# A change to a kernel

A Trainium2 kernel in raw Bass. Each change is traced through the code before it is run; then its result is given, and at the end why.

## The inputs

From the reference program:

~~~python
D_MODEL = 1024
BATCH = 1
SEQ = 256
DEPTH = 2
DEC_BATCH = 1
DEC_SEQ = 256
PAST_LEN = 128
N_EVEN = (DEPTH + 1) // 2
N_ODD = DEPTH // 2
EPS = 1e-6
SSD_HEADS = 16
SSD_HEAD_DIM = 64
SSD_INNER = SSD_HEADS * SSD_HEAD_DIM
SSD_GROUPS = 2
SSD_HPG = SSD_HEADS // SSD_GROUPS
SSD_STATE = 128
SSD_CONV = 3
SSD_CHUNK = 128
SSD_CONV_DIM = SSD_INNER + 2 * SSD_GROUPS * SSD_STATE
MLA_HEADS = 8
MLA_Q_LORA = 256
MLA_KV_LORA = 128
MLA_NOPE = 128
MLA_ROPE = 64
MLA_V = 128
MLA_QBLOCK = 128
ROPE_THETA = 10000.0
EVEN_IN = SSD_INNER + SSD_CONV_DIM + 2 * SSD_HEADS + MLA_Q_LORA + MLA_KV_LORA + MLA_ROPE
EVEN_MIX = SSD_INNER + MLA_HEADS * MLA_V
GLA_HEADS = 4
GLA_KEY = D_MODEL // 2
GLA_VAL = D_MODEL
GLA_HK = GLA_KEY // GLA_HEADS
GLA_HV = GLA_VAL // GLA_HEADS
GLA_GATE_RANK = 16
GLA_GATE_NORM = 16.0
GLA_CHUNK = 64
ODD_IN = 2 * GLA_KEY + 2 * GLA_VAL + 2 * GLA_GATE_RANK
D_FF = 2816
FFN_CONV = 3
kernel_name = 'hybrid_ssd_mla_gla_encoder'
~~~

The reference program's inputs, by name, type and shape:

~~~text
x_prompt: float32 [1, 256, 1024]
x_sample: float32 [1, 256, 1024]
hyb_w_in: float32 [1, 1024, 3040]
ssd_conv_w: float32 [1, 3, 1536]
ssd_conv_b: float32 [1, 1536]
ssd_a_log: float32 [1, 2, 16]
ssd_dt_bias: float32 [1, 2, 16]
ssd_d: float32 [1, 16]
ssd_norm_w: float32 [1, 1024]
mla_q_norm_w: float32 [1, 256]
mla_w_qb: float32 [1, 256, 1536]
mla_kv_norm_w: float32 [1, 128]
mla_w_kvb: float32 [1, 128, 2048]
hyb_w_out: float32 [1, 2048, 1024]
gla_w_in: float32 [1, 1024, 3104]
gla_w_gk2: float32 [1, 2, 16, 512]
gla_b_gk: float32 [1, 2, 512]
gla_norm_w: float32 [1, 256]
gla_w_out: float32 [1, 1024, 1024]
ffn_w_in: float32 [2, 1024, 5632]
ffn_conv_w: float32 [2, 3, 5632]
ffn_conv_b: float32 [2, 5632]
ffn_w_out: float32 [2, 2816, 1024]
norm_w: float32 [2, 4, 1024]
~~~

## The kernel

This version passes the check below. Parts that the changes do not touch are left out, as marked.

~~~python
from contextlib import ExitStack
import concourse.bass as bass
import numpy as np
from concourse import mybir
F32, F32R = mybir.dt.float32, mybir.dt.float32r
ACT, ALU, AX = mybir.ActivationFunctionType, mybir.AluOpType, mybir.AxisListType
P = 128
D = 1024
KD = D // P
SEQ, NREQ = 256, 2
T = SEQ * NREQ
NBLK = T // P
# ... lines 13 to 15 left out
QLORA, NOPE, ROPE, MHEADS = 256, 128, 64, 8
QSCALE = float(NOPE + ROPE) ** -0.5
GLA_HEADS, CH = 4, 64
# ... lines 19 to 21 left out
FF = 2816 // P
FOUT_PARTS = (8, 7, 7)
STREAM = [("hin", 24, (KD,)), ("mla", 8, (6, 4)), ("hout", 16, (KD,)), ("fin0", 2 * FF, (KD,)), ("fout0", 24, FOUT_PARTS),
          ("gin", 25, (KD,)), ("gout", 8, (KD,)), ("fin1", 2 * FF, (KD,)), ("fout1", 24, FOUT_PARTS)]
BASE, BLOCKS, _at = {}, [], 0
for _n, _c, _k in STREAM:
    BASE[_n] = _at
    _at += _c
# ... lines 30 to 35 stand in the diff
    had, seen = {s: s - 2 * SLOTS for s in range(SLOTS)}, [0] * MORE_SLOTS
    slot, after, loads, split_at = [], [], [], {}
    for f in range(TOTAL):
        first = [lo for lo, _ in WIDE if f in (lo, lo + 1)]
        if first:
            s, last = SLOTS + f - first[0], first[0] - 4
        else:
            wide = any(lo <= f < hi for lo, hi in WIDE)
# ... lines 44 to 55 left out
GROUP = {0: 4, 1: 3, 2: 4}
OUT = {0: ("hout", 2), 1: ("fout0", 3), 2: ("gout", 1), 3: ("fout1", 3)}
# ... lines 58 to 63 stand in the diff
               ("kvn", 1), ("bgk", 8), ("glan", 2), ("fw0", 132), ("fw1", 132), ("fb0", 44), ("fb1", 44), ("eps", 1)]:
    PCOLS[_n] = _at
    _at += _c
NPARAM = _at
# ... lines 68 to 70 left out
def build_program(nc, x_in, w_stream, w_gk, params, consts, rope, glac, out):
    ctx = ExitStack()
    with ctx:
        sems = {}
        def sem(name):
            if name not in sems:
                sems[name] = ctx.enter_context(nc.semaphore(name))
            return sems[name]
        def sb(name, cols, dtype=F32, stack=ctx, parts=P):
            return stack.enter_context(nc.sbuf_tensor(name, [parts, cols], dtype))
        xres = sb("xres", KD * T)
        raw, wlo, whi = [], [], []
# ... lines 83 to 100 left out
        par = sb("par", NPARAM)
        ident = sb("ident", P)
        ones = sb("ones", SEQ)
        small = sb("small", 16)
        with ExitStack() as s:
            xw_hi = sb("xw_hi", KD * T, F32R, s)
            xw_lo = sb("xw_lo", KD * T, F32R, s)
# ... lines 108 to 117 left out
        with ExitStack() as s:
# ... lines 119 to 122 left out
            cosin = sb("cosin", 2 * T, F32, s)
# ... lines 124 to 169 left out
        with ExitStack() as s:
# ... lines 171 to 175 left out
            with ExitStack() as q:
                with ExitStack() as q2:
                    wgk = sb("wgk", 2 * 4 * P, F32, q2)
# ... lines 179 to 196 left out
                gmask = sb("gmask", T + CH, F32, q)
                tri = sb("tri", 2 * P, F32, q)
# ... lines 199 to 204 left out
        bank = [ctx.enter_context(nc.psum_tensor(f"bank{i}", [P, T], F32)) for i in range(8)]
        def ck(t, c, n=1):
            return t[:, bass.ds(c * T, n * T)]
        def ckr(t, c, r, n=1):
            return t[:].rearrange("p (c r s) -> p c r s", r=NREQ, s=SEQ)[:, c:c + n, r]
        def of_request(t, r, n=SEQ):
            return t[:, r * n:(r + 1) * n]
        def prm(name, c=0):
            return par[:, bass.ds(PCOLS[name] + c, 1)]
# ... lines 214 to 232 left out
        raw_in = [sem(f"raw_in{i}") for i in range(MORE_SLOTS)]
        w_hi, w_lo, mm = sem("w_hi"), sem("w_lo"), sem("mm_block")
# ... lines 235 to 237 left out
        def load(sp, f):
            name, u, k0, kts = BLOCKS[f]
            if f in (WIDE[0][0], WIDE[0][0] + 1):
                sp.wait_ge(sem("mla_o"), MHEADS)
            elif f in (WIDE[1][0], WIDE[1][0] + 1):
                sp.wait_ge(sem("gla_s"), 2 * GLA_HEADS)
            elif f >= SLOTS:
                sp.wait_ge(mm, AFTER[f] + 1)
            sp.dma_start(raw[SLOT[f]][:, 0:kts * P], w_stream[name][u][:, k0 * P:(k0 + kts) * P]).then_inc(
                raw_in[SLOT[f]], 16)
        def hi(act, f):
            s, n = SLOT[f], BLOCKS[f][3] * P
            act.wait_ge(raw_in[s], LOADS[f] * 16)
# ... lines 251 to 257 stand in the diff
            for f in SPLIT_AT.get(at, ()):
                hi(act, f)
        def los(pool, at):
            for f in SPLIT_AT.get(at, ()):
                lo(pool, nc.gpsimd, f)
        def three(f, out_ap, ah, al, w, start, stop):
            s = SLOT[f]
            wh, wl = whi[s][:, w * P:(w + 1) * P], wlo[s][:, w * P:(w + 1) * P]
            first = nc.tensor.matmul(out_ap, wh, ah, start=start, stop=False)
            nc.tensor.matmul(out_ap, wh, al, start=False, stop=False)
            return first, nc.tensor.matmul(out_ap, wl, ah, start=False, stop=stop)
        def product(pe, f, out_ap, a_hi, a_lo, kts=None, k0=0, w0=0, start=True, stop=True, by_chunk=None, r=None,
# ... lines 270 to 276 stand in the diff
                if r is None:
                    ah, al = ck(a_hi, k0 + k), ck(a_lo, k0 + k)
                else:
                    ah, al = ckr(a_hi, k0 + k, r)[:, 0], ckr(a_lo, k0 + k, r)[:, 0]
                first, last = three(f, out_ap, ah, al, w0 + k, start and k == 0, stop and k == kts - 1)
                if frees_last and k == 0:
                    first.then_inc(mm, 1)
                if beside and done + k + 1 in beside:
                    beside[done + k + 1]()
            if last_of_block:
                last.then_inc(mm, 1)
            return last
        def m_norm(k):
            return (k // 2) * 32 + (k % 2) * 16 + 8
        def x_norm(k):
            return ((k + 1) // 2) * 32 + ((k + 1) % 2) * 16
# ... lines 293 to 304 left out
        def pe_out(pe, k, a_of_block, first_by_chunk=None, first_beside=None, banks_free=None):
            name, per = OUT[k]
            base = BASE[name]
            for c in range(GROUPED.get(k, 0), EARLY[k]):
# ... lines 309 to 314 left out
                for b in range(per):
                    src_hi, src_lo, k0, ready = a_of_block(b)
# ... lines 317 to 322 left out
            for r in range(NREQ):
                done = 0
                for c in LATE[k]:
# ... lines 326 to 329 left out
                    for b in range(per):
                        f = base + c * per + b
                        src_hi, src_lo, k0, ready = a_of_block(b)
                        last = product(pe, f, late_bank(k, c, r), src_hi, src_lo, k0=k0, r=r,
                                       start=b == 0, stop=b == per - 1, wait=r == 0, last_of_block=r == 1, done=done,
# ... lines 335 to 361 left out
        def pe_group(pe, k, name, banks):
            base = BASE[name]
            for r in range(NREQ):
                for c in range(KD):
# ... lines 366 to 372 stand in the diff
                            last.then_inc(mm, 1)
                    if r == 0 and c == 0:
# ... lines 375 to 377 left out
        def pe_res_sums(pe, k):
            pe.wait_ge(sem("res_red"), of("res_red", k) + NREQ)
            for b in range(NBLK):
                last = nc.tensor.matmul(bank[7][:, 4 + b:5 + b], sqacc[:, b * P:(b + 1) * P], ones[:, 0:1],
# ... lines 382 to 387 left out
        def act_out(act, k, m_tile, between=None):
            name, per = OUT[k]
            base = BASE[name]
            for c in range(EARLY[k]):
# ... lines 392 to 394 left out
                act.wait_ge(mm, base + (c + 1) * per)
# ... lines 396 to 399 left out
                nc.scalar.activation(ck(m_tile, c), obank(k, c)[:], ACT.Copy,
                                     scale=prm("norm", m_norm(k) + c)).then_inc(sem("out_m"), 1)
            his(act, base + EARLY[k] * per)
            nc.scalar.activation(small[:, k + 1:k + 2], prm("eps"), ACT.Sqrt)
            def late(r):
                for i, c in enumerate(LATE[k]):
                    if r == 0:
                        act.wait_ge(sem("out_late"), of("out_late", k) + i + 1)
                    else:
                        act.wait_ge(mm, base + (c + 1) * per)
                    nc.scalar.activation(of_request(cbuf[2 + i], r), late_bank(k, c, r),
                                         ACT.Square).then_inc(sem("out_lsq"), 1)
                    nc.scalar.activation(ckr(m_tile, c, r)[:, 0], late_bank(k, c, r), ACT.Copy,
                                         scale=prm("norm", m_norm(k) + c)).then_inc(sem("out_m"), 1)
# ... lines 414 to 435 left out
        def act_res_high(act, k, r, c0, c1):
            for c in range(c0, c1):
                act.wait_ge(sem("res_x"), of("res_x", k) + r * PAIRS + c // 2 + 1)
                nc.scalar.activation(ckr(xw_hi, c, r)[:, 0], ckr(xres, c, r)[:, 0], ACT.Copy,
                                     scale=prm("norm", x_norm(k) + c)).then_inc(sem("res_hi"), 1)
# ... lines 441 to 444 left out
        def act_res_rstd(act, k, at):
            act.wait_ge(sem("res_ss"), of("res_ss", k) + 1)
            nc.scalar.activation(small[:, 12:16], bank[7][:, 4:8], ACT.Sqrt, bias=prm("eps"),
                                 scale=1.0 / D).then_inc(sem("res_sd"), 1)
# ... lines 449 to 480 left out
        def dve_res(dve, k, m_tile):
# ... lines 482 to 485 left out
            def scale(r, i):
# ... lines 487 to 493 left out
            def last(i):
# ... lines 495 to 499 left out
                dve.wait_ge(sem("res_t"), of("res_t", k) + PAIRS + i + 1)
                x = ckr(xres, 2 * i, 1, 2)
                nc.vector.tensor_tensor(x, x, at, ALU.add).then_inc(sem("res_x"), 1)
            def add(r, i):
                dve.wait_ge(sem("res_t"), of("res_t", k) + r * PAIRS + i + 1)
                x = ckr(xres, 2 * i, r, 2)
                nc.vector.tensor_tensor(x, x, ckr(m_tile, 2 * i, r, 2), ALU.add).then_inc(sem("res_x"), 1)
            reciprocals(0)
            for r in range(NREQ):
# ... lines 509 to 513 left out
                for i in range(PAIRS):
# ... lines 515 to 517 left out
                    if i < PAIRS - 1 and k < 3:
                        scale(r, i + 1)
# ... lines 520 to 524 left out
        def dve_res_low(dve, k, r, c):
            dve.wait_ge(sem("res_hi"), of("res_hi", k) + r * KD + c + 1)
            nc.vector.scalar_tensor_tensor(out=ckr(xw_lo, c, r)[:, 0], in0=ckr(xres, c, r)[:, 0],
# ... lines 528 to 534 stand in the diff
            nc.vector.tensor_tensor(wgk_r[low, :], wgk[low, :], wgk_r[low, :].bitcast(F32), ALU.subtract).then_inc(
                sem("gate_w"), 1)
        def dve_res_rstd(dve, k, sqx):
            for r in range(NREQ):
                dve.wait_ge(sem("res_sq"), of("res_sq", k) + (r + 1) * PAIRS)
                nc.vector.tensor_reduce(of_request(sqacc, r),
                                        sqx[:].rearrange("p (c r s) -> p r s c", c=KD, r=NREQ)[:, r], AX.X,
                                        ALU.add).then_inc(sem("res_red"), 1)
            dve.wait_ge(sem("res_sd"), of("res_sd", k) + 1)
            nc.vector.reciprocal(small[:, 12:16], small[:, 12:16]).then_inc(sem("res_rs"), 1)
# ... lines 545 to 579 stand in the diff
                                           scalar=prm(w, of), in1=req(dst[:])[:, :, 1:SEQ], op0=ALU.mult,
                                           op1=ALU.add).then_inc(sem(taps), 1)
            dve.wait_ge(sem(taps), 2 * count + 1)
            nc.vector.scalar_tensor_tensor(out=req(dst[:])[:, :, 0:SEQ - 1], in0=req(src[:])[:, :, 1:SEQ],
                                           scalar=prm(w, of + 2 * n), in1=req(dst[:])[:, :, 0:SEQ - 1], op0=ALU.mult,
# ... lines 585 to 598 left out
        def act_fin(act, l):
            base = BASE[f"fin{l}"]
            for t in range(FF):
                for u in range(2):
# ... lines 603 to 605 left out
                    nc.scalar.activation(cbuf[u][:], ubuf[u][:], ACT.Identity, bias=prm(f"fb{l}", u * FF + t),
                                         scale=prm(f"fw{l}", 2 * FF + u * FF + t)).then_inc(sem("fin_mid"), 1)
# ... lines 608 to 616 left out
                nc.scalar.activation(ck(g_hi, t), cbuf[3][:], ACT.Copy).then_inc(sem("fin_hi"), 1)
        def dve_fin(dve, l):
            base = BASE[f"fin{l}"]
            def low(t):
                dve.wait_ge(sem("fin_hi"), of("fin_hi", l) + t + 1)
                nc.vector.tensor_tensor(ck(g_lo, t), cbuf[3][:], ck(g_hi, t).bitcast(F32), ALU.subtract).then_inc(
                    sem("fin_lo"), 1)
            for t in range(FF):
                for u in range(2):
                    j = 2 * t + u
                    dve.wait_ge(mm, base + j + 1)
# ... lines 628 to 652 left out
        def pe_hin(pe):
            base = BASE["hin"]
            pe_start(pe, [hbank(j) for j in range(3)])
            def block(j):
                if j == 22:
                    pe.wait_ge(sem("cb_set"), NBLK)
                elif j == 23:
                    pe.wait_ge(sem("hin_u"), 22)
                elif 5 <= j <= 20:
                    pe.wait_ge(sem("hin_u"), j - 2)
                product(pe, base + j, hbank(j)[:], xw_hi, xw_lo,
                        beside={1: lambda: pe_res_sums(pe, -1), 6: lambda: pe_res_spread(pe, -1)} if j == 3 else None)
# ... lines 665 to 671 stand in the diff
            for j in range(2 * SIDE, 24):
                block(j)
# ... lines 674 to 681 left out
        def act_hin(act):
            base = BASE["hin"]
            def conv(t, ft):
                for u in range(2):
# ... lines 686 to 689 left out
                    nc.scalar.activation(cbuf[u][:], ubuf[u][:], ACT.Identity, bias=prm("cb", c),
                                         scale=prm("cw", 12 + c)).then_inc(sem("hin_mid"), 1)
# ... lines 692 to 728 left out
            for j in range(2 * Z0, 24):
                gate(j)
                i = j - TURN0
                if 0 <= i < NBLK:
                    act.wait_ge(sem("xs_T"), 2 * i + 1)
                    nc.scalar.activation(xtok[0][:, i * T:(i + 1) * T], bank[4][:],
                                         ACT.Copy).then_inc(sem("xtok_act"), 1)
# ... lines 736 to 738 left out
        def dve_hin(dve):
            base = BASE["hin"]
            for j in range(4):
                dve.wait_ge(mm, base + j + 1)
# ... lines 743 to 745 left out
            def first(u):
                dve.wait_ge(mm, base + 2 * CONV0 + u + 1)
                scaled(dve, ubuf[u][:], hbank(2 * CONV0 + u)).then_inc(sem("hin_u"), 1)
            dve_dt(dve, first)
            def conv(t, ft):
                for u in range(2):
                    c = 2 * t + u - 4
                    if c >= 2:
                        dve.wait_ge(mm, base + 2 * t + u + 1)
# ... lines 755 to 757 left out
                    c = 2 * t + u - 4
                    dve_taps(dve, ubuf[u], cbuf[u], "cw", 12, c, "hin_mid", "hin_taps", c)
# ... lines 760 to 766 stand in the diff
                dve.wait_ge(mm, base + j + 1)
                if j < 2 * Z0 + 2:
# ... lines 769 to 794 left out
        def act_dt(act):
            act.wait_ge(sem("hin_u"), 1)
            nc.scalar.activation(cbuf[2][0:64, :], mq[0:64, 0:T], ACT.Abs,
                                 bias=prm("dtb")[0:64]).then_inc(sem("dt_act"), 1)
            act.wait_ge(sem("dt_act"), 1)
            nc.scalar.activation(cbuf[2][0:64, :], cbuf[2][0:64, :], ACT.Exp, scale=-1.0).then_inc(sem("dt_act"), 1)
            nc.scalar.activation(small[0:64, 0:1], prm("alog")[0:64], ACT.Exp).then_inc(sem("dt_act"), 1)
            act.wait_ge(sem("dt_act"), 3)
            nc.scalar.activation(cbuf[3][0:64, :], cbuf[2][0:64, :], ACT.Ln,
                                 bias=ones[0:64, 0:1]).then_inc(sem("dt_act"), 1)
# ... lines 805 to 812 left out
        def sp_reach(sp, c):
# ... lines 814 to 819 left out
            for u in range(2):
                for d in range(2):
                    row, at = 32 * d + 2 * c + u, P * (1 - d)
                    to = req(reach[c % 2][u * HDIM:(u + 1) * HDIM, :])[:, :, at:at + P]
                    sp.dma_start(to, req(gt_rows[row:row + 1, :])[:, :, at:at + P].broadcast_to([HDIM, NREQ, P])).then_inc(
# ... lines 825 to 831 left out
        def dve_dt_first(dve):
            dve.wait_ge(sem("hin_u"), 1)
            nc.vector.tensor_scalar(dt_f, mq[0:64, 0:T], prm("dtb")[0:64], DT_LEAST, ALU.add, ALU.max).then_inc(
                sem("dt_dve"), 1)
        def dve_dt(dve, meanwhile):
# ... lines 837 to 864 left out
            step(nc.vector.tensor_tensor(at_lo[:], a_f, at_both[0:64, :].bitcast(F32), ALU.subtract))
            dve.wait_ge(sem("dt_act"), 5)
            step(nc.vector.tensor_tensor(u_f, cbuf[2][0:64, :], a_f, ALU.subtract))
        def dve_dt_by_token(dve):
            dve.wait_ge(sem("dt_T"), 1)
# ... lines 870 to 876 stand in the diff
            nc.scalar.activation(never_r[:], con("never", 2 * P), ACT.Copy).then_inc(sem("picks"), 1)
        def pe_dt_turn(pe):
# ... lines 879 to 1034 left out
        def act_group_deviation(act):
            for g in range(2):
                act.wait_ge(sem("ssd_ss"), g + 1)
                nc.scalar.activation(group_rstd[g][:], bank[6 + g][:], ACT.Sqrt, bias=prm("eps"),
                                     scale=2.0 / D).then_inc(sem("ssd_sd"), 1)
# ... lines 1040 to 1054 left out
        def pe_spread(pe, n, first=False):
# ... lines 1056 to 1067 left out
        def pe_ssd(pe):
# ... lines 1069 to 1107 left out
            nc.tensor.matmul(bank[6][:], ones[:, 0:P], group_rstd[0][:], start=True, stop=True).then_inc(
# ... lines 1109 to 1113 left out
        def act_mla_deviation(act):
            act.wait_ge(sem("dt_dve"), 12)
            for i, n in enumerate((P, QLORA)):
                act.wait_ge(sem("mla_ss"), i + 1)
                nc.scalar.activation(cbuf[2 + i][:], bank[6 + i][:], ACT.Sqrt, bias=prm("eps"),
                                     scale=1.0 / n).then_inc(sem("mla_sd"), 1)
        def pe_mla_squares(pe):
            pe.wait_ge(sem("mla_sq"), 3)
            sq = [ebuf[i][:] for i in range(3)]
            nc.tensor.matmul(bank[6][:], ones[:, 0:P], sq[0], start=True, stop=True).then_inc(sem("mla_ss"), 1)
            nc.tensor.matmul(bank[7][:], ones[:, 0:P], sq[1], start=True, stop=False)
            nc.tensor.matmul(bank[7][:], ones[:, 0:P], sq[2], start=False, stop=True).then_inc(sem("mla_ss"), 1)
# ... lines 1126 to 1133 left out
        def act_mla_prep(act):
            act.wait_ge(sem("mla_n"), 3)
            act.wait_ge(sem("ssd_y"), 8)
            for i in range(2):
                nc.scalar.activation(ck(qn_hi, i), ck(mq, 2 + i), ACT.Copy, scale=prm("qn", i)).then_inc(
                    sem("mla_hi"), 1)
            act.wait_ge(sem("ssd_y"), 12)
            nc.scalar.activation(ckv_hi[:], ck(mq, 1), ACT.Copy, scale=prm("kvn")).then_inc(sem("mla_hi"), 1)
        def dve_mla_low(dve):
            for i, (dst, src, w) in enumerate(((ck(qn_lo, 0), ck(qn_hi, 0), prm("qn", 0)),
                                               (ck(qn_lo, 1), ck(qn_hi, 1), prm("qn", 1)),
                                               (ckv_lo[:], ckv_hi[:], prm("kvn")))):
                dve.wait_ge(sem("mla_hi"), i + 1)
                nc.vector.scalar_tensor_tensor(out=dst, in0=ck(mq, 1 + (i + 1) % 3), scalar=w, in1=src.bitcast(F32),
                                               op0=ALU.mult, op1=ALU.subtract).then_inc(sem("mla_lo"), 1)
        def pe_mla_prep(pe):
            pe.wait_ge(sem("ssd_both"), HEADS - 1)
# ... lines 1151 to 1157 stand in the diff
                                        ALU.mult).then_inc(sem("mla_kd"), 1)
        def dve_mla_prep(dve):
# ... lines 1160 to 1162 left out
        MLA_FIRST = ("rope", "q0", "k0", "v0", "v1", "q1", "k1")
        MLA_PARTS = ("q0", "k0", "v0", "v1", "rope", "q1", "k1")
# ... lines 1165 to 1172 left out
        def pe_mla(pe):
            base = BASE["mla"]
            def made(i, e):
                return 6 * i + e
            def queries(i, u):
# ... lines 1178 to 1184 stand in the diff
                        wait=False).then_inc(sem("mla_g"), 1)
            def keys(i, u):
                if u:
                    if i:
                        pe.wait_ge(sem("mla_pT_act"), 2 * i - 1)
# ... lines 1190 to 1196 stand in the diff
                        wait=False, frees_last=u == 1).then_inc(sem("mla_g"), 1)
            def by_token(i):
                s = SLOT[base + 2 * i + 1]
                for e in range(2):
# ... lines 1201 to 1204 left out
                    for h in range(2):
# ... lines 1206 to 1208 left out
                        nc.tensor.matmul(o, ckv_hi[:, tok], whi[s][:, 2 * P:4 * P], start=True, stop=False)
                        nc.tensor.matmul(o, ckv_lo[:, tok], whi[s][:, 2 * P:4 * P], start=False, stop=False)
                        last = nc.tensor.matmul(o, ckv_hi[:, tok], wlo[s][:, 2 * P:4 * P], start=False, stop=True)
                    last.then_inc(sem("mla_g"), 1)
            def rope(i):
# ... lines 1214 to 1220 stand in the diff
                        wait=False).then_inc(sem("mla_g"), 1)
            def even_part(i):
                queries(i, 0)
                keys(i, 0)
            def odd_part(i):
                rope(i)
                queries(i, 1)
                keys(i, 1)
            def scores(n):
# ... lines 1230 to 1234 left out
                for r in range(NREQ):
                    keys_of = slice(r * SEQ, (r + 1) * SEQ)
                    for qb in range(2):
                        o = bank[2 + r][:, qb * SEQ:(qb + 1) * SEQ]
                        q = slice(r * SEQ + qb * P, r * SEQ + (qb + 1) * P)
                        first = nc.tensor.matmul(o, qh[u][:, q], kh[u][:, keys_of], start=True, stop=False)
                        if n == 0 and r == 0 and qb == 0:
                            first.then_inc(mm, 1)
# ... lines 1243 to 1367 left out
        def dve_mla(dve):
            def rope(i, u):
# ... lines 1370 to 1385 left out
            def norm(n):
# ... lines 1387 to 1435 left out
        def pe_gin(pe):
# ... lines 1437 to 1457 left out
            for t in range(G0, 12):
# ... lines 1459 to 1468 left out
                                                   ck(gqkv, 8 + half * 4 + c)[:, blk * P:(blk + 1) * P], ident[:])
                    last.then_inc(sem("v_T"), 1)
# ... lines 1471 to 1479 stand in the diff
                if t:
# ... lines 1481 to 1484 left out
                nc.scalar.activation(cbuf[0][:], bank[4][:], ACT.Abs, bias=prm("bgk", t)).then_inc(sem("gate_act"), 1)
                act.wait_ge(sem("gate_act"), 3 * t + 1)
                nc.scalar.activation(cbuf[0][:], cbuf[0][:], ACT.Exp, scale=-1.0).then_inc(sem("gate_act"), 1)
# ... lines 1488 to 1490 left out
                nc.scalar.activation(cbuf[1][:], cbuf[0][:], ACT.Ln, bias=ones[:, 0:1]).then_inc(sem("gate_act"), 1)
# ... lines 1492 to 1494 left out
            nc.scalar.activation(carry[:], carry[:], ACT.Exp, scale=GK_NORM).then_inc(sem("carry_exp"), 1)
            for n in range(4):
                act_gate_exps(act, n)
            for t in range(G0, 12):
                for u in range(2):
# ... lines 1500 to 1503 left out
                    if u == 0:
                        act.wait_ge(sem("v_T"), 2 * (t - G0) + 1)
                        nc.scalar.activation(vtok[:, (t - G0) * D:(t - G0) * D + T], bank[2][:], ACT.Copy).then_inc(
# ... lines 1507 to 1536 left out
        def dve_gin(dve):
            base = BASE["gin"]
            def part(d):
                def body(t, ft):
                    for u in range(2):
                        dve.wait_ge(mm, base + 2 * t + u + 2)
# ... lines 1543 to 1551 left out
                    nc.vector.tensor_tensor(ubuf[0][:], ubuf[0][:], cbuf[1][:], ALU.subtract).then_inc(
                        sem("gate_sub"), 1)
                    dve.wait_ge(sem("gate_sub"), t + 1)
                    nc.vector.tensor_tensor_scan(out=way(d, gl[:, bass.ds(t * T, T)]),
                                                 data0=way(d, gmask[:, d:d + T]), data1=way(d, ubuf[0][:]),
# ... lines 1557 to 1559 left out
            dve.wait_ge(mm, base + 1)
            scaled(dve, lr[:], gbank(0)).then_inc(sem("gin_u"), 1)
            dve.wait_ge(sem("gin_u"), 1)
            nc.vector.tensor_copy(lr_r[:], lr[:]).then_inc(sem("gate_lr"), 1)
            dve.wait_ge(sem("gate_lr"), 1)
# ... lines 1565 to 1572 stand in the diff
            part(1)(G0 - 1, G0 - 1)
            dve.wait_ge(sem("gate_scan"), G0)
            dve_carries(dve)
            for t in range(G0, 12):
                for u in range(2):
                    dve.wait_ge(mm, base + 2 * t + u + 2)
# ... lines 1579 to 1608 left out
        def act_gate_exps(act, n):
# ... lines 1610 to 1616 left out
            nc.scalar.activation(qt[n % 4][:], gl[:, f], ACT.Exp, scale=GK_NORM).then_inc(sem("gla_e"), 1)
            nc.scalar.activation(ek[n % 4][:], gl[:, f], ACT.Exp, scale=-GK_NORM).then_inc(sem("gla_e"), 1)
# ... lines 1619 to 1623 left out
        def dve_keys(dve, n):
# ... lines 1625 to 1633 left out
            if d == 0:
                own = kks(n)[:, :, 0:3 * step].rearrange("p r (c y) -> p r c y", y=step)[:, :, :, 0:CH]
                first, other = 0, 3
            else:
                own = kks(n)[:, :, CH:].rearrange("p r (c y) -> p r c y", y=step)[:, :, :, SEQ:]
                first, other = 1, 0
# ... lines 1640 to 1673 left out
        def pe_gla(pe):
# ... lines 1675 to 1724 left out
            def outs(hd):
# ... lines 1726 to 1732 stand in the diff
                        first, last = three(base + c, bank[c][:], ck(xw_hi, k), ck(xw_lo, k), k, k == 0, k == KD - 1)
                    if hd == GLA_HEADS - 1:
                        last.then_inc(mm, 1)
# ... lines 1736 to 1758 left out
        def act_gla(act):
            def cross_scores(hd, d):
# ... lines 1761 to 1763 left out
                for r in range(NREQ):
                    at = (2 * r + d) * SEQ + (1 - d) * P
                    nc.scalar.activation(att[hd % 2][:, at:at + P],
                                         sbank(d, r)[:, d * SEQ + (1 - d) * P:d * SEQ + (2 - d) * P],
                                         ACT.Copy, scale=QG).then_inc(sem("gla_att_b" if d else "gla_att_f"), 1)
            def outs(hd):
                for w in range(2):
                    act.wait_ge(sem("gla_o"), 2 * hd + w + 1)
                    nc.scalar.activation(ck(gqkv, 8 + 2 * hd + w), bank[5 + w][:], ACT.Copy).then_inc(
# ... lines 1773 to 1777 left out
            def deviation(hd):
                act.wait_ge(sem("gla_ss"), hd + 1)
                at = slice(hd * NBLK, (hd + 1) * NBLK)
                nc.scalar.activation(gsum[:, at], bank[7][:, at], ACT.Sqrt, bias=prm("eps"),
                                     scale=1.0 / (2 * P)).then_inc(sem("gla_sd"), 1)
            def high(hd):
                for c in (2 * hd, 2 * hd + 1):
                    act.wait_ge(sem("gla_fin"), 2 * c + 2)
                    nc.scalar.activation(ck(xw_hi, c), ck(gg, c), ACT.Copy).then_inc(sem("gla_hi"), 1)
# ... lines 1787 to 1815 left out
        def dve_gla(dve):
# ... lines 1817 to 1849 left out
            def low(hd):
                if hd == 1:
                    dve.wait_ge(sem("gla_lo"), 2)
                dve.wait_ge(sem("gla_o"), 2 * hd + 2)
                for c in (2 * hd, 2 * hd + 1):
                    dve.wait_ge(sem("gla_hi"), c + 1)
                    nc.vector.tensor_tensor(ck(xw_lo, c), ck(gg, c), ck(xw_hi, c).bitcast(F32),
                                            ALU.subtract).then_inc(sem("gla_lo"), 1)
# ... lines 1858 to 1882 left out
        def pool_gla(pool):
# ... lines 1884 to 1895 left out
            for c in range(2):
                pool.wait_ge(sem("gla_hi"), c + 1)
                nc.gpsimd.tensor_tensor(ck(xw_lo, c), ck(gg, c), ck(xw_hi, c).bitcast(F32),
                                        ALU.subtract).then_inc(sem("gla_lo"), 1)
            lo(pool, nc.gpsimd, BASE["gout"] + 3)
            squares(3)
            for f in (4, 5):
                lo(pool, nc.gpsimd, BASE["gout"] + f)
# ... lines 1904 to 1916 stand in the diff
                if f == BASE["hin"] + 16:
                    sp_reach(sp, 0)
                    sp_reach(sp, 1)
                if f == REACH_AT:
                    for c in range(2, KD):
                        sp_reach(sp, c)
                load(sp, f)
            for r in range(NREQ):
                for i in range(PAIRS):
                    if r == NREQ - 1 and i == PAIRS - 1:
# ... lines 1927 to 1940 stand in the diff
            act_out(act, 0, m_hyb)
            act_res(act, 0, m_hyb)
# ... lines 1943 to 1948 left out
            act_res(act, 2, m_gla)
            act_fin(act, 1)
# ... lines 1951 to 1958 stand in the diff
            pool_hin(pool)
            pool_ssd(pool)
# ... lines 1961 to 1968 left out
            pool_out(pool, 3)
            m, x = (ckr(t, KD - 2, 1, 2) for t in (m_ffn, xres))
# ... lines 1971 to 1983 stand in the diff
            dve_hin(dve)
# ... lines 1985 to 1998 left out
        def _(pe):
# ... lines 2000 to 2019 left out
def _layout(i):
# ... lines 2021 to 2029 left out
    sample["hin"] = _tiles(i["hyb_w_in"][0], cols)
    qb, kvb = i["mla_w_qb"][0], i["mla_w_kvb"][0]
    queries, keys = [], []
    for h in range(0, MHEADS, 2):
        q_at, kv_at = h * (NOPE + ROPE), h * 2 * P
        nope = [q_at + a(P), q_at + NOPE + ROPE + a(P)]
        rope = np.concatenate([q_at + NOPE + a(ROPE), q_at + 2 * NOPE + ROPE + a(ROPE)])
# ... lines 2037 to 2050 left out
    wgk = np.zeros((P, 2, 4 * P), f32)
# ... lines 2052 to 2055 left out
    par = np.zeros((P, NPARAM), f32)
# ... lines 2057 to 2077 left out
def _constants():
# ... lines 2079 to 2094 left out
    gmask = np.tile((np.arange(T + CH) % CH != 0).astype(f32), (P, 1))
    return cst, np.concatenate(table, 1), np.concatenate([gmask, f32(QG) * up, f32(QG) * up.T], 1)
def kernel(**inputs):
# ... lines 2098 to 2101 left out
    cst, rope, glac = _constants()
# ... lines 2103 to 2113 left out
~~~

## The check

Each version is built for the chip and then run in the instruction-level simulator with its race detector on. The run must end, and the outputs must be finite and agree with the reference within bounds. A version can fail by a data race, a semaphore race, a deadlock, NaN or inf, wrong values, a read of memory that it has not written, or a refusal by the build. The simulator fills memory that was never written with NaN and refuses most reads of bytes that still belong to an earlier tile. The race detector takes semaphore waits and drains, with what follows from them, as order. Queue order serves between TensorE's matmuls and transposes, except in the row-tile case below; on another engine it does not order a compute instruction's write after an earlier compute instruction's read, whatever the distance. It also counts as data races, when nothing orders them, two engines on one PSUM bank and 32-partition quadrant, reads included; two matmuls from different row tiles of one tiling mode into one bank and quadrant; and two Pool instructions in which different Q7 cores both read or both write the same 16 partitions, the cores being counted from each operand's start partition. A wait on an engine's compute instruction covers its earlier compute instructions. Most reads of SBUF or PSUM bytes last written under another tensor's name are refused, padding included.

## Change 1, to the kernel above

~~~diff
--- before.py
+++ after.py
@@ -30,6 +30,8 @@
     BLOCKS += [(_n, _u // len(_k), sum(_k[:_u % len(_k)]), _k[_u % len(_k)]) for _u in range(_c)]
 TOTAL = _at
 SLOTS, MORE_SLOTS = 4, 6
+PIECES, FIRST = ((0, 2), (2, 4), (4, 8)), 2
+HALVES = ((0, 4), (4, 8))
 SLOT_AT = FF * T * 2 + 640
 WIDE = [(BASE["hout"] + 4, BASE["gin"] + 9), (BASE["gout"] + 3, TOTAL)]
 def _slots():
@@ -58,6 +60,7 @@
 PAIRS = KD // 2
 TURN = {0: 2, 1: 3, 2: 2, 3: 4}
 GROUPED = {2: 4}
+WARM = 4
 PCOLS = {}
 _at = 0
 for _n, _c in [("norm", 64), ("cw", 36), ("cb", 12), ("dtb", 1), ("alog", 1), ("dskip", 8), ("ssdn", 8), ("qn", 2),
@@ -251,7 +254,7 @@
             nc.scalar.activation(whi[s][:, 0:n], raw[s][:, 0:n], ACT.Copy).then_inc(w_hi, 1)
         def lo(eng, engine, f):
             s, n = SLOT[f], BLOCKS[f][3] * P
-            eng.wait_ge(w_hi, f + 1)
+            eng.wait_ge(w_hi, f + 1 - FIRST)
             engine.tensor_tensor(wlo[s][:, 0:n], raw[s][:, 0:n], whi[s][:, 0:n].bitcast(F32),
                                  ALU.subtract).then_inc(w_lo, 1)
         def his(act, at):
@@ -270,7 +273,7 @@
                     last_of_block=True, wait=True, frees_last=False, beside=None, done=0):
             kts = BLOCKS[f][3] if kts is None else kts
             if wait:
-                pe.wait_ge(w_lo, f + 1)
+                pe.wait_ge(w_lo, f + 1 - FIRST)
             for k in range(kts):
                 if by_chunk is not None:
                     pe.wait_ge(sem(by_chunk[0]), by_chunk[1] + k0 + k + 1)
@@ -366,7 +369,7 @@
                     pe.wait_ge(sem("res_lo"), of("res_lo", k) + r * KD + c + 1)
                     for j in range(GROUP[k]):
                         if r == 0 and c == 0:
-                            pe.wait_ge(w_lo, base + j + 1)
+                            pe.wait_ge(w_lo, base + j + 1 - FIRST)
                         first, last = three(base + j, of_request(banks[j], r), ckr(xw_hi, c, r)[:, 0],
                                             ckr(xw_lo, c, r)[:, 0], c, c == 0, c == KD - 1)
                         if r == 1 and c == KD - 1:
@@ -528,7 +531,7 @@
                                            scalar=prm("norm", x_norm(k) + c), in1=ckr(xw_hi, c, r)[:, 0].bitcast(F32),
                                            op0=ALU.mult, op1=ALU.subtract).then_inc(sem("res_lo"), 1)
         def dve_gate_weights(dve):
-            dve.wait_ge(sem("wgk_in"), 16)
+            dve.wait_ge(sem("gla_in"), 48)
             nc.vector.tensor_copy(wgk_r[:], wgk[:]).then_inc(sem("gate_w"), 1)
             dve.wait_ge(sem("gate_w"), 1)
             low = slice(64, 96)
@@ -545,35 +548,80 @@
             if k == 1:
                 dve_gate_weights(dve)
             dve.wait_ge(sem("res_rstd"), of("res_rstd", k) + 1)
+        def piece(t, q, of=PIECES):
+            return t[:, of[q][0] * P:of[q][1] * P]
+        def load_piece(eng, q):
+            eng.dma_start(piece(raw[0], q), piece(w_stream["hin"][0], q)).then_inc(
+                sem(f"w0_in{q}") if q else raw_in[0], 16)
+        def load_x(sp, i):
+            r, c = i // PAIRS, 2 * (i % PAIRS)
+            at = (r * KD + c) * SEQ
+            sp.dma_start(ckr(xres, c, r, 2), x_in[:, at:at + 2 * SEQ].rearrange("p (c s) -> p c s", s=SEQ)).then_inc(
+                sem(f"x_in{i}"), 16)
         def act_start(act):
-            hi(act, 0)
+            def high(r, c):
+                if c % 2 == 0:
+                    act.wait_ge(sem(f"x_in{r * PAIRS + c // 2}"), 16)
+                nc.scalar.activation(ckr(xw_hi, c, r)[:, 0], ckr(xres, c, r)[:, 0], ACT.Copy,
+                                     scale=prm("norm", x_norm(-1) + c)).then_inc(sem("res_hi"), 1)
+            def first_high(q):
+                act.wait_ge(sem(f"w0_in{q}") if q else raw_in[0], 16)
+                nc.scalar.activation(piece(whi[0], q), piece(raw[0], q), ACT.Copy).then_inc(sem("w0_hi"), 1)
+            first_high(0)
+            act.wait_ge(sem("norm_in"), 16)
+            high(0, 0)
+            high(0, 1)
+            first_high(1)
+            for c in range(2, KD):
+                high(0, c)
+            for c in range(KD):
+                high(1, c)
             act.wait_ge(sem("par_in"), 16)
-            for r in range(NREQ):
-                for c in range(KD):
-                    if c % 2 == 0:
-                        act.wait_ge(sem(f"x_in{r * PAIRS + c // 2}"), 16)
-                    nc.scalar.activation(ckr(xw_hi, c, r)[:, 0], ckr(xres, c, r)[:, 0], ACT.Copy,
-                                         scale=prm("norm", x_norm(-1) + c)).then_inc(sem("res_hi"), 1)
-            hi(act, 1)
             hi(act, 2)
             for r in range(NREQ):
                 act_res_squares(act, -1, r, zbuf)
         def pool_start(pool):
-            pool.wait_ge(w_lo, 2)
+            def low(f, q, of=PIECES):
+                nc.gpsimd.tensor_tensor(piece(wlo[f], q, of), piece(raw[f], q, of), piece(whi[f], q, of).bitcast(F32),
+                                        ALU.subtract).then_inc(sem("first_lo"), 1)
+            pool.wait_ge(sem("w0_hi"), 2)
+            low(0, 1)
+            pool.wait_ge(sem("w0_in2"), 16)
+            nc.gpsimd.tensor_copy(piece(whi[0], 2), piece(raw[0], 2)).then_inc(sem("first_hi"), 1)
+            pool.wait_ge(sem("first_hi"), 1)
+            low(0, 2)
+            pool.wait_ge(raw_in[1], 16)
+            nc.gpsimd.tensor_copy(whi[1][:], raw[1][:]).then_inc(sem("first_hi"), 1)
+            pool.wait_ge(sem("first_hi"), 2)
+            for h in range(2):
+                low(1, h, HALVES)
             lo(pool, nc.gpsimd, 2)
         def dve_start(dve):
-            lo(dve, nc.vector, 0)
+            dve.wait_ge(sem("w0_hi"), 1)
+            nc.vector.tensor_tensor(piece(wlo[0], 0), piece(raw[0], 0), piece(whi[0], 0).bitcast(F32),
+                                    ALU.subtract).then_inc(sem("dve_first"), 1)
             for r in range(NREQ):
                 for c in range(KD):
                     dve_res_low(dve, -1, r, c)
-            lo(dve, nc.vector, 1)
         def pe_start(pe, banks):
-            pe.wait_ge(sem("ones_set"), 1)
+            pe.wait_ge(sem("dve_first"), 1)
+            for _ in range(WARM):
+                nc.tensor.matmul(bank[7][:, 0:SEQ], ones[:, 0:P], ones[:], start=True, stop=True)
             for r in range(NREQ):
-                product(pe, 0, of_request(banks[0], r), xw_hi, xw_lo, r=r, wait=r == 0, last_of_block=r == 1,
-                        by_chunk=("res_lo", r * KD))
-            for j in (1, 2):
-                product(pe, j, banks[j][:], xw_hi, xw_lo)
+                for c in range(KD):
+                    if r == 0 and c == 0:
+                        pe.wait_ge(sem("dve_first"), 2)
+                    elif r == 0 and c in (2, 4):
+                        pe.wait_ge(sem("first_lo"), c // 2)
+                    pe.wait_ge(sem("res_lo"), r * KD + c + 1)
+                    first, last = three(0, of_request(banks[0], r), ckr(xw_hi, c, r)[:, 0], ckr(xw_lo, c, r)[:, 0], c,
+                                        c == 0, c == KD - 1)
+            last.then_inc(mm, 1)
+            for h in range(2):
+                pe.wait_ge(sem("first_lo"), h + 3)
+                product(pe, 1, banks[1][:], xw_hi, xw_lo, kts=KD // 2, k0=h * KD // 2, w0=h * KD // 2, start=h == 0,
+                        stop=h == 1, last_of_block=h == 1, wait=False)
+            product(pe, 2, banks[2][:], xw_hi, xw_lo)
         def dve_taps(dve, src, dst, w, n, of, center, taps, count):
             dve.wait_ge(sem(center), count + 1)
             nc.vector.scalar_tensor_tensor(out=req(dst[:])[:, :, 1:SEQ], in0=req(src[:])[:, :, 0:SEQ - 1],
@@ -665,7 +713,7 @@
             for j in range(3, 2 * SIDE):
                 if j == 4:
                     pe.wait_ge(sem("ident_in"), 16)
-                    pe.wait_ge(sem("cst_in"), 16)
+                    pe.wait_ge(sem("cst_in"), 32)
                 block(j)
             pe_dt_turn(pe)
             pe_mla_squares(pe)
@@ -760,7 +808,7 @@
             turns(dve, CONV0, SIDE, conv)
             dve_dt_by_token(dve)
             turns(dve, SIDE, Z0, conv)
-            dve.wait_ge(sem("cst_in"), 16)
+            dve.wait_ge(sem("cst_in"), 32)
             dve.wait_ge(sem("ident_in"), 16)
             for j in range(2 * Z0, 24):
                 u = j % 2
@@ -870,7 +918,7 @@
             nc.vector.tensor_copy(cols[:], bank[2][:]).then_inc(sem("dt_dve"), 1)
         def act_picks(act):
             act.wait_ge(sem("ident_in"), 16)
-            act.wait_ge(sem("cst_in"), 16)
+            act.wait_ge(sem("cst_in"), 32)
             for h in (slice(0, 64), slice(64, 128)):
                 nc.scalar.activation(ident_r[h, :], ident[h, h], ACT.Copy).then_inc(sem("picks"), 1)
             nc.scalar.activation(eye_r[:], ident[:], ACT.Copy).then_inc(sem("picks"), 1)
@@ -1151,7 +1199,6 @@
             nc.tensor.matmul(bank[2][:], con("seldup"), ck(mq, 0), start=True, stop=True)
             nc.tensor.matmul(bank[3][:], con("selrot"), ck(mq, 0), start=True, stop=True).then_inc(sem("mla_kr"), 1)
         def dve_mla_rotated(dve):
-            dve.wait_ge(sem("rope_in"), 16)
             dve.wait_ge(sem("mla_kr"), 1)
             for i in range(2):
                 nc.vector.tensor_tensor(kr_part[i][:], bank[2 + i][:], cosin[:, i * T:(i + 1) * T],
@@ -1178,7 +1225,7 @@
                 if u:
                     pe.wait_ge(sem("mla_act"), made(i, 4 if i else 2))
                 elif i:
-                    pe.wait_ge(w_lo, base + 2 * i + 1)
+                    pe.wait_ge(w_lo, base + 2 * i + 1 - FIRST)
                     pe.wait_ge(sem("mla_act"), made(i, 0))
                     pe.wait_ge(sem("mla_qr"), 4 * i)
                 product(pe, base + 2 * i, bank[u][:], qn_hi, qn_lo, kts=2, w0=2 * u, last_of_block=False,
@@ -1190,7 +1237,7 @@
                     else:
                         pe.wait_ge(sem("mla_act"), made(0, 3))
                 else:
-                    pe.wait_ge(w_lo, base + 2 * i + 2)
+                    pe.wait_ge(w_lo, base + 2 * i + 2 - FIRST)
                     if i:
                         pe.wait_ge(sem("mla_act"), made(i, -1))
                 product(pe, base + 2 * i + 1, k_bank(i, u)[:], ckv_hi, ckv_lo, kts=1, w0=u, last_of_block=False,
@@ -1214,7 +1261,7 @@
                 if i:
                     pe.wait_ge(sem("mla_act"), made(i, 3))
                 else:
-                    pe.wait_ge(w_lo, base + 1)
+                    pe.wait_ge(w_lo, base + 1 - FIRST)
                     pe.wait_ge(sem("mla_lo"), 3)
                     pe.wait_ge(sem("ssd_y"), 13)
                 product(pe, base + 2 * i, rope_bank(i)[:], qn_hi, qn_lo, kts=2, w0=4, last_of_block=False,
@@ -1471,9 +1518,9 @@
                 block(2 + 2 * t)
         def act_gla_loads(act):
             act.wait_ge(sem("out_m"), of("out_m", 2))
-            act.dma_start(wgk[:], w_gk).then_inc(sem("wgk_in"), 16)
-            act.dma_start(gmask[:], glac[:, 0:T + CH]).then_inc(sem("gmask_in"), 16)
-            act.dma_start(tri[:], glac[:, T + CH:T + CH + 2 * P]).then_inc(sem("tri_in"), 16)
+            act.dma_start(wgk[:], w_gk).then_inc(sem("gla_in"), 16)
+            act.dma_start(gmask[:], glac[:, 0:T + CH]).then_inc(sem("gla_in"), 16)
+            act.dma_start(tri[:], glac[:, T + CH:T + CH + 2 * P]).then_inc(sem("gla_in"), 16)
         def act_gin(act):
             base = BASE["gin"]
             def body(t, ft):
@@ -1565,8 +1612,6 @@
             low = slice(32, 64)
             nc.vector.tensor_tensor(lr_r[low, :], lr[low, :], lr_r[low, :].bitcast(F32), ALU.subtract).then_inc(
                 sem("gate_lr"), 1)
-            dve.wait_ge(sem("gmask_in"), 16)
-            dve.wait_ge(sem("tri_in"), 16)
             part(0)(0, 0)
             turns(dve, 1, 4, part(0))
             turns(dve, 4, G0 - 1, part(1))
@@ -1726,7 +1771,7 @@
                 base = BASE["gout"]
                 for c in range(GROUPED[2]):
                     if hd == 0:
-                        pe.wait_ge(w_lo, base + c + 1)
+                        pe.wait_ge(w_lo, base + c + 1 - FIRST)
                     for k in (2 * hd, 2 * hd + 1):
                         if c == 0:
                             pe.wait_ge(sem("gla_lo"), k + 1)
@@ -1904,13 +1949,16 @@
         block = ctx.enter_context(nc.Block())
         @block.sync
         def _(sp):
-            load(sp, 0)
-            for r in range(NREQ):
-                for i in range(PAIRS):
-                    at = (r * KD + 2 * i) * SEQ
-                    sp.dma_start(ckr(xres, 2 * i, r, 2), x_in[:, at:at + 2 * SEQ].rearrange(
-                        "p (c s) -> p c s", s=SEQ)).then_inc(sem(f"x_in{r * PAIRS + i}"), 16)
+            load_x(sp, 0)
+            load_x(sp, 1)
+            load_piece(sp, 2)
+            load_x(sp, 2)
+            load_x(sp, 3)
             load(sp, 1)
+            load_x(sp, 4)
+            sp.dma_start(par[:, 64:], params[:, 64:]).then_inc(sem("par_in"), 16)
+            for i in range(5, 8):
+                load_x(sp, i)
             load(sp, 2)
             sp.dma_start(ident[:], consts[:, 0:P]).then_inc(sem("ident_in"), 16)
             for f in range(3, TOTAL):
@@ -1927,14 +1975,15 @@
                         break
                     sp.wait_ge(sem("res_x"), of("res_x", 3) + r * PAIRS + i + 1)
                     sp.dma_start(ckr(out, 2 * i, r, 2), ckr(xres, 2 * i, r, 2)).then_inc(sem("out_stored"), 16)
-            sp.wait_ge(sem("out_stored"), (NREQ * PAIRS - 1) * 16)
-            sp.wait_ge(sem("last_stored"), 16)
+            sp.wait_ge(sem("out_stored"), NREQ * PAIRS * 16)
         @block.scalar
         def _(act):
-            act.dma_start(par[:], params).then_inc(sem("par_in"), 16)
+            load_piece(act, 0)
+            act.dma_start(par[:, 0:64], params[:, 0:64]).then_inc(sem("norm_in"), 16)
+            load_piece(act, 1)
             act_start(act)
             act.dma_start(cst[:], consts[:, P:NCONST]).then_inc(sem("cst_in"), 16)
-            act.dma_start(cosin[:], rope).then_inc(sem("rope_in"), 16)
+            act.dma_start(cosin[:], rope).then_inc(sem("cst_in"), 16)
             act_hin(act)
             act_ssd(act)
             act_mla(act)
@@ -1951,8 +2000,8 @@
             act_out(act, 3, m_ffn)
             act.wait_ge(sem("last_sp"), 1)
             nc.scalar.activation(rstd[:, 0:SEQ], bank[5][:, 0:SEQ], ACT.Copy).then_inc(sem("last_rstd"), 1)
-            act.wait_ge(sem("last_x"), 1)
-            act.dma_start(ckr(out, KD - 2, 1, 2), ckr(xres, KD - 2, 1, 2)).then_inc(sem("last_stored"), 16)
+            act.wait_ge(sem("last_x"), 2)
+            act.dma_start(ckr(out, KD - 2, 1, 2), ckr(xres, KD - 2, 1, 2)).then_inc(sem("out_stored"), 16)
         @block.gpsimd
         def _(pool):
             pool_start(pool)
@@ -1971,13 +2020,13 @@
             pool.wait_ge(sem("out_m"), of("out_m", 4))
             pool.wait_ge(sem("last_rstd"), 1)
             nc.gpsimd.tensor_tensor(m, m, rstd[:, 0:SEQ].unsqueeze(1).broadcast_to([P, 2, SEQ]), ALU.mult).then_inc(
-                sem("last_t"), 1)
-            pool.wait_ge(sem("last_t"), 1)
+                sem("last_x"), 1)
+            pool.wait_ge(sem("last_x"), 1)
             nc.gpsimd.tensor_tensor(x, x, m, ALU.add).then_inc(sem("last_x"), 1)
         @block.vector
         def _(dve):
-            nc.vector.memset(ones[:], 1.0).then_inc(sem("ones_set"), 1)
-            dve.wait_ge(sem("ones_set"), 1)
+            nc.vector.memset(ones[:], 1.0).then_inc(sem("dve_first"), 1)
+            dve.wait_ge(sem("dve_first"), 1)
             dve_start(dve)
             dve.wait_ge(sem("ident_in"), 16)
             dve_res_rstd(dve, -1, zbuf)
~~~

### Trace

1. The diff, hunk by hunk.
 - Constants `PIECES`, `FIRST = 2`, `HALVES` and `WARM = 4` are added.
 - `lo`, `product`, `pe_group`, the MLA waits and the gout wait subtract `FIRST` from counts on `w_hi` or `w_lo`.
 - `dve_gate_weights` waits `gla_in` 48. The loads of `wgk`, `gmask` and `tri` share `gla_in`, and the waits on `gmask_in` and `tri_in` go.
 - Start section: block 0 is loaded in pieces of 2, 2 and 4 chunks. Its high and low parts are split over Activation, Vector and Pool. Block 1 goes wholly to Pool. The semaphores are `w0_in1`, `w0_in2`, `w0_hi`, `first_hi`, `first_lo` and `dve_first`.
 - `pe_start` gets four warm matmuls into `bank[7]`, its own loop for block 0, and a halved block 1.
 - `cst_in` takes two DMAs, with waits at 32. `rope_in` goes.
 - `par` is loaded as columns 0:64 (`norm_in`) and 64: (`par_in`).
 - The end: `last_stored` merges into `out_stored`, and `last_t` into `last_x`.

2. Counts on `w_hi` and `w_lo`. Blocks 0 and 1 no longer increment either. The first `hi(act, 2)` gives `w_hi` = 1, and `lo(pool, ..., 2)` waits 2+1-2 = 1 and gives `w_lo` = 1. `product(pe, 2)` waits 1. Block 3 needs 2 and 2, and a middle block such as hin 16 needs 15. The printed waits in `pe_group`, queries, keys, rope and `outs` carry the same shift. Each count equals the number of blocks from 2 through f, so it is exact. Left-out lines may hold other users, and nothing printed shows one.

3. Raw slot 0. `load_piece(act, 0)` adds 16 to `raw_in[0]`. Pieces 1 and 2 use `w0_in1` and `w0_in2`, also 16 each. Could a later load of slot 0 meet a count early? A block above 3 waits `mm` at `AFTER[f] + 1`, and `mm` reaches 1 only at the end of block 0. Its second load then brings `raw_in[0]` to 32, which is `LOADS[f] * 16`. One increment stands behind each value. Column ranges are 0:256, 256:512 and 512:1024, so the 1024 columns are covered once.

4. Who fills block 0's operands.
 - Piece 0: Activation writes `whi[0]` and `w0_hi` becomes 1. Vector waits 1, writes `wlo[0]`, and `dve_first` becomes 2 (the memset of `ones` made it 1). The Tensor engine waits 2 before c = 0.
 - Piece 1: `w0_hi` becomes 2, and Pool waits 2 and makes `first_lo` 1. The Tensor engine waits c // 2 = 1 at c = 2.
 - Piece 2: Pool waits `w0_in2`, copies to `whi[0]` (`first_hi` 1), waits 1, subtracts, and `first_lo` becomes 2. The Tensor engine waits 2 at c = 4.
 Through these waits the writes of `whi` by Activation and Pool are also ordered before the matmuls, so no chunk is read early.

5. Block 1. Pool waits `raw_in[1]` 16, copies, waits `first_hi` 2, and makes halves that bring `first_lo` to 3 and 4. The loop waits h + 3, thus 3 and 4. With h = 0, `k0` = `w0` = 0, start is true at k = 0 and there is no stop. With h = 1, `k0` = `w0` = 8 // 2 = 4, start is false and stop falls at k = 3. The group over `banks[1]` is one chain of 24 matmuls, and `mm` becomes 2 once. `res_lo` reached 16 in block 0's wait at r = 1, c = 7, which covers all of `xw_hi` and `xw_lo`.

6. Is the Pool work legal? Its operands are SBUF tensors starting at partition 0, so each Q7 core keeps its own 16 partitions. The Trainium skill's GPSIMD reference says consecutive Pool instructions are no barrier across cores and calls for a semaphore wait. The copy-to-subtract pairs have that wait through `first_hi`. `whi[1][:]` and `raw[1][:]` are whole tensors whose allocation is left out. `three` and `load` use at most 8*128 = 1024 columns of such a slot, which load 1 fills. A wider slot would be a fault, but no printed line suggests it.

7. Block 0's loop. For r = 0 the first start clears bits for `banks[0]`, c = 0 to 7 accumulate, and stop falls at c = 7. The r = 1 start clears bits again after the first half is complete, and the halves are disjoint columns. The Trainium skill's PSUM page says only bits are cleared, so the data of r = 0 stays. `last.then_inc(mm, 1)` fires once.

8. The warm matmuls read `ones[:, 0:128]` and `ones[:]` (256 columns) after `dve_first` 1. They write `bank[7][:, 0:256]`, one bank. The next printed user of `bank[7]` is `pe_res_sums`, also on the Tensor engine and issued beside block 3. Activation reads columns 4:8 only after `res_ss`. No second engine touches the bank during the warm-up. The start flag of `pe_res_sums` is in left-out lines. Its operands and columns are not changed.

9. `par` in two parts. `x_norm(-1)` is 0 and norm fills columns 0 to 63, so `high` needs only `norm_in`, awaited before `high(0, 0)`. `dve_res_low` waits `res_hi`, which follows it. Who reads columns 64 and up? Activation waits `par_in` before `hi(act, 2)`. Pool passes `w_hi` ≥ 1 in `lo(..., 2)`, which comes after that wait. Vector passes `res_sq` in `dve_res_rstd`, whose squares come after it too. All three engines inherit the order.

10. `x_in` and deadlock. SP issues x 0, x 1, piece 2, x 2, x 3, block 1, x 4, par, x 5 to 7 and block 2 with no wait. Activation's two pieces and norm are also unconditional. `first_high(1)` stands after `high(0, 1)`, needing only x 0 and norm. Pool then waits on nothing later than that until `w_hi` 1, and Activation's path to `hi(act, 2)` waits only on DMAs. No cycle forms.

11. `cst_in`: two DMAs add 16 each, and the printed waits in `pe_hin`, `dve_hin` and `act_picks` ask for 32, the full total, so a mix of partial increments cannot satisfy them. `cosin` is read in `dve_mla_rotated` behind `mla_kr`, whose matmuls the Tensor engine issues after its own `cst_in` 32. The removed `rope_in` wait is thus replaced.

12. `gla_in`: three DMAs total 48, and Vector waits 48 in `dve_gate_weights` at k = 1, before `dve_gin` uses `gmask`. The loads follow one another after a single `out_m` wait, so the larger count needs nothing that the old `wgk_in` wait did not reach. Later readers behind Vector keep their order.

13. The end. Pool's multiply gives `last_x` 1, Pool waits 1, and the add gives 2. Activation waits 2 before the store. SP stores 7 pairs and Activation stores 1, giving 8*16 = 128, and SP waits `NREQ * PAIRS * 16` = 128. That value needs every DMA complete.

14. Semaphores: seven names go and eight come, a net of one more. No buffer is added.

15. Weighing. No printed access lacks an order, and the counts agree at each stage. The riskiest new access is the Tensor engine's read of `whi[0]` and `wlo[0]` chunks 4 to 7, which Pool now writes. It is closed by `pe.wait_ge(sem("first_lo"), c // 2)` with Pool's `first_hi` wait. What remains is a stale wait in left-out lines. The forecast is a pass.

Verdict before the run: it passes the check (chance of passing: 88 in 100).

### Result

The version passed the check. It also gave the right result on a Trainium2 chip.

## Why change 1 passed

A near version deadlocked:

~~~text
DeadlockException: Deadlock detected!
simulate(): machine quiescent with 46 timeline(s) still parked — deadlock:
  core 0 I-2493: parked on SemWait { wait: SyncWait { sync_type: semaphore, id: 106, ant_name: Some("w_hi"), wait_mode: sem_ge_imm, wait_value: Some(3), wait_reg: None }, receive_overhead_ns: 35 }
[cut]
~~~

From that version to this one:

~~~diff
--- before.py
+++ after.py
@@ -605,5 +605,5 @@
                     dve_res_low(dve, -1, r, c)
         def pe_start(pe, banks):
-            pe.wait_ge(sem("ones_set"), 1)
+            pe.wait_ge(sem("dve_first"), 1)
             for _ in range(WARM):
                 nc.tensor.matmul(bank[7][:, 0:SEQ], ones[:, 0:P], ones[:], start=True, stop=True)
~~~

The easiest break is the renamed first handshake. The new `memset` of `ones` ends in `.then_inc(sem("dve_first"), 1)`, and no printed line of the new version increments `ones_set`. `pe_start` therefore holds only because it opens with `pe.wait_ge(sem("dve_first"), 1)`, which the memset meets. The later wait for 2 is met by Vector's low part of piece 0.

The near version differs in that one line: it kept `pe.wait_ge(sem("ones_set"), 1)`. The Tensor engine stops there before its first matmul, so `mm` stays at 0 and loads that wait `AFTER[f] + 1` are not issued. The message shows a wait on `w_hi` for 3. With `f + 1 - FIRST` that is likely the low part of block 4, whose load waits on `mm`. This parked wait is a consequence; the printed part of the message does not name `ones_set`. The deciding rule is from the code: each `wait_ge` needs increments on that same name that reach its value. The 46 parked timelines fit a stop at the start.

The trace in hindsight. The forecast was right. Steps 4 and 8 decided it: the memset brings `dve_first` to 1, the low part of piece 0 brings it to 2, and the Tensor engine waits on those values. Step 10's search for a cycle would not by itself find a wait on a name without an increment.

Step 3 is false in "A block above 3 waits `mm` at `AFTER[f] + 1`": four blocks, the first two of each `WIDE` range, wait `mla_o` or `gla_s` instead; they sit in slots 4 and 5, so its point on slot 0 stands.

Steps 2, 6, 8, 9, 11 and 12 rested partly on left-out lines (other count users, slot width, bank users, who raises `res_sq`, engine order, `tri` readers). The pass settles these for the checked run.

To carry over. When a change renames or merges a start-up semaphore, pair each wait on every engine with increments on that same name and check that they reach its value; a wait left on the old name stops the engine for ever.
